# A change to a kernel

A Trainium2 kernel in raw Bass. Each change is traced through the code before it is run; then its result is given, and at the end why.

## The inputs

From the reference program:

~~~python
D_MODEL = 1024
BATCH = 1
SEQ = 1024
DEPTH = 1
DEC_BATCH = 8
DEC_SEQ = 8
PAST_LEN = 256
PAGE_SIZE = 128
POOL_WIDTH = D_MODEL // 4
SGU_WIDTH = D_MODEL // 4
ATT_WIDTH = D_MODEL // 2
MIX_WIDTH = POOL_WIDTH + SGU_WIDTH + ATT_WIDTH
POOL_WINDOWS = (2, 4, 8, 16)
POOL_GROUPS = len(POOL_WINDOWS)
POOL_GROUP_DIM = POOL_WIDTH // POOL_GROUPS
POOL_WMAX = max(POOL_WINDOWS)
POOL_BUF = POOL_WMAX - 1
SGU_GROUPS = 4
SGU_GROUP_DIM = SGU_WIDTH // SGU_GROUPS
SGU_CHUNK = 128
N_HEADS = 8
HEAD_DIM = ATT_WIDTH // N_HEADS
N_KV = 2
REP = N_HEADS // N_KV
N_BRANCH = 3
CMP_BLOCK = 32
CMP_HIDDEN = 2 * HEAD_DIM
SEL_BLOCK = 64
CMP_PER_SEL = SEL_BLOCK // CMP_BLOCK
N_SEL = 16
WINDOW = 512
Q_BLOCK = 128
FORCED_SCORE = 1e4
IN_WIDTH = POOL_WIDTH + 2 * SGU_WIDTH + ATT_WIDTH + N_BRANCH * 2 * N_KV * HEAD_DIM + N_HEADS * N_BRANCH
N_BUCKETS = 32
REL_MAX_DIST = 128
N_EXPERTS = 16
N_GROUPS = 4
EXPERTS_PER_GROUP = N_EXPERTS // N_GROUPS
TOP_K = 2
D_EXPERT = 512
LN_EPS = 1e-5
~~~

The reference program's inputs, by name, type and shape:

~~~text
x_prompt: float32 [1, 1024, 1024]
x_sample: float32 [8, 8, 1024]
cache_cmp_kv: float32 [1, 20, 128, 2, 2, 64]
cache_sel_kv: float32 [1, 20, 128, 2, 2, 64]
state_win_kv: float32 [1, 8, 256, 2, 2, 64]
state_pool: float32 [1, 8, 15, 256]
page_table: int32 [8, 2]
c_prompt: float32 [1, 1024]
c_sample: float32 [8, 1024]
w_in: float32 [1, 1024, 2072]
w_out: float32 [1, 1024, 1024]
pool_w: float32 [1, 4, 64, 64]
pool_scale: float32 [1, 256]
sgu_ln_g: float32 [1, 256]
sgu_ln_b: float32 [1, 256]
sgu_w: float32 [1, 4, 128, 128]
sgu_b: float32 [1, 4, 128]
cmp_pe: float32 [1, 2, 32, 64]
cmp_w1: float32 [1, 2, 2048, 128]
cmp_w2: float32 [1, 2, 128, 64]
rel_bias: float32 [32, 8]
w_mod: float32 [1, 1024, 6144]
b_mod: float32 [1, 6144]
ln_g: float32 [1, 2, 1024]
ln_b: float32 [1, 2, 1024]
router_w: float32 [1024, 16]
router_b: float32 [16]
moe_w_gate: float32 [1, 16, 1024, 512]
moe_w_up: float32 [1, 16, 1024, 512]
moe_w_down: float32 [1, 16, 512, 1024]
~~~

## The kernel

This version passes the check below. Parts that the changes do not touch are left out, as marked.

~~~python
import math
from contextlib import ExitStack
import numpy as np
import concourse.bass as bass
from concourse import mybir
F32, F32R, BF16, I32 = mybir.dt.float32, mybir.dt.float32r, mybir.dt.bfloat16, mybir.dt.int32
ALU, ACT, AX = mybir.AluOpType, mybir.ActivationFunctionType, mybir.AxisListType
P = 128
D = 1024
KT = D // P
SEQ, NB, JS = 1024, 8, 8
NS = NB * JS
NP_TILES = SEQ // P
NT = NP_TILES + 1
TOK = SEQ + NS
PAST, PAGE = 256, 128
NPAGE = PAST // PAGE
# ... lines 18 to 20 left out
HD, NKV, REP, NH = 64, 2, 4, 8
# ... lines 22 to 25 left out
IN_W = G0 + 3 * NH
CB, NC_P, NC_S = 32, SEQ // 32, PAST // 32
WIN_TILES = 4
NBUCK = 32
TABW = 1152
NE, DE, MB = 16, 512, 128
# ... lines 32 to 37 left out
W_, MIX_ = 0, KT * IN_W
# ... lines 39 to 41 left out
VS_ = KT_ + 2 * TOK
KVR_ = VS_ + NT * 256
XH_ = KVR_ + 2 * 3 * KVW
S1_ = XH_ + 3 * D
CPH_ = S1_ + 2816
# ... lines 47 to 49 left out
PART = KT * DE
# ... lines 51 to 62 left out
    ident = np.eye(P)
# ... lines 64 to 125 left out
def allocate(c, drop, *tensors):
# ... lines 127 to 129 left out
    return [c.stacks[-1].enter_context(c.nc.sbuf_tensor(name, [P, n], kind)) for name, n, kind in tensors]
# ... lines 131 to 145 left out
def setup(nc, ctx, t):
# ... lines 147 to 149 left out
    c.psum = ctx.enter_context(nc.psum_tensor("psum", [P, 8 * 512], F32))
    c.sem = lambda name: ctx.enter_context(nc.semaphore(name))
    c.early = []
    def early_sem(name):
        c.early.append(nc.alloc_semaphore(name))
        return c.early[-1]
    c.early_sem = early_sem
    def view(off, *dims):
        n = 1
        for d in dims:
            n *= d
        assert off >= L_ or off + n <= L_
        a = c.low[:, off:off + n] if off < L_ else c.high[:, off - L_:off - L_ + n]
        names = "abcd"[:len(dims)]
        if len(dims) == 1:
            return a
        lhs = " ".join(names)
        return a.rearrange(f"p ({lhs}) -> p {lhs}", **{k: d for k, d in zip(names, dims)})
    c.view = view
    c.bank = lambda b, n=512: c.psum[:, b * 512:b * 512 + n]
    keep = c.keep
    c.ident = keep[:, 0:P]
# ... lines 172 to 174 left out
    c.page = ctx.enter_context(nc.sbuf_tensor("page", [1, NB * NPAGE], I32))
# ... lines 176 to 184 left out
    c.tab_d = nc.dram_tensor("tab_d", (NH, P, TABW), F32).ap()
# ... lines 186 to 189 left out
    c.mix = view(MIX_, KT, TOK)
    c.bias = view(L_, NH, D)
    c.qT = view(QT_, 4, TOK)
    c.kT = view(KT_, 2, TOK)
    c.vs = view(VS_, NT, 2, 2, HD)
# ... lines 195 to 226 left out
    src = c.t["w_mod"][0].rearrange("(k p) n -> p k n", p=P)[:, 4 * hh:4 * hh + 4, v * D:(v + 1) * D]
# ... lines 228 to 250 left out
    src = bass.AP(tensor=c.t["b_mod"].tensor, offset=v * D, ap=[[0, 9], [1, D]])
# ... lines 252 to 257 left out
    nc, t, sem = c.nc, c.t, c.early_sem
# ... lines 259 to 374 left out
def block_projection(c):
    nc, t, sem = c.nc, c.t, c.early_sem
# ... lines 377 to 388 left out
     link) = (sem(n) for n in (
         "xT_ready", "h_act", "h_dve", "z_ready", "z_act", "z_dve", "q_done", "q_evac", "kT_ready", "kT_evac",
         "pd_ready", "pd_evac", "po_ready", "po_evac", "sg_ready", "sgo_ready", "so_ready", "so_evac", "vn_ready",
         "st_ready", "sqrt_done", "v_copied", "sg_tmp", "vn_link"))
# ... lines 393 to 397 left out
    with nc.Block() as block:
# ... lines 399 to 616 left out
        def _(dve):
            links = [0]
            def linked(ins):
                links[0] += 1
                ins.then_inc(link, 1)
                dve.wait_ge(link, links[0])
            def h_part(i):
# ... lines 624 to 632 left out
                for k in range(KT):
                    src = c.bank(k // 4)[:, (k % 4) * P:(k % 4) * P + NS].rearrange("p (b j) -> p b j", b=NB)
                    dst = hT[i % 2][:, k, 0:NS].rearrange("p (b j) -> p b j", b=NB)
                    scale = c.modT[:, KT + k, 1:9].unsqueeze(2).to_broadcast([P, NB, JS])
# ... lines 637 to 641 left out
            for i in range(NT + 1):
                last = i - 1
# ... lines 644 to 654 left out
                if i >= 1:
# ... lines 656 to 667 left out
                    bias = c.sgu_b if last < smp else c.sgu_bS
# ... lines 669 to 693 left out
C2_ = KVR_ + 5120
NATW_ = W_ + 12480
def block_compression(c):
    nc, t, sem = c.nc, c.t, c.early_sem
    NPAIR = (SEQ + NB * PAST) // 2
    xcT = c.view(W_, 4, NPAIR)
    w1 = c.view(W_ + 4 * NPAIR, 2, CB // 2, P)
    o = W_ + 4 * NPAIR + 2 * (CB // 2) * P
# ... lines 702 to 704 left out
    pe_n = c.view(o + P, P)
    peT = c.view(o + 2 * P, 2, CB // 2)
    hid = c.view(o + 2 * P + 32, 2, 2, NC_P + NC_S * NB)
    assert o + 2 * P + 32 + 384 <= NATW_
# ... lines 709 to 715 stand in the diff
    nat_in = [sem(f"nat_in{s}") for s in range(3)]
    nt_ps, nt_ev, pe_ps, pe_ev, hid_ps, hid_ev, kc_ps, kc_ev, zeroed = (sem(n) for n in (
        "nt_ps", "nt_ev", "pe_ps", "pe_ev", "hid_ps", "hid_ev", "kc_ps", "kc_ev", "zeroed"))
    c.natw_in, c.gate_done = c.sem("natw_in"), c.sem("gate_done")
    tiles = NPAIR // P
    n_dma = [0, 0, 0]
    need = []
    for n in range(tiles):
        n_dma[n % 3] += 2 if n < 4 else 4
        need.append(16 * n_dma[n % 3])
    with nc.Block() as block:
        @block.sync
        def _(sp):
            sp.dma_start(pe_n[0:32, :], t["cmp_pe"][0].rearrange("s (c q) d -> (s c) (q d)", q=2)).then_inc(pe_in, 16)
            for n in range(tiles):
                if n >= 3:
                    sp.wait_ge(nt_ps, n - 2)
                dst = nat[n % 3]
                if n < 4:
                    src = t["o_cmp_p"][0, 0, n * 256:(n + 1) * 256].rearrange("(p q) s g d -> p q (s g) d", q=2)
                    for q in range(2):
                        sp.dma_start(dst[:, :, q, :], src[:, q]).then_inc(nat_in[n % 3], 16)
                else:
                    b = n - 4
                    for pg in range(NPAGE):
                        at = b * NPAGE + pg
                        page = sp.value_load(c.page[0:1, at:at + 1], min_val=0, max_val=t["cache_cmp_kv"].shape[1] - 1)
                        src = t["cache_cmp_kv"][0, bass.ds(page, 1)].rearrange("n (p q) s g d -> p q (n s g) d", q=2)
                        for q in range(2):
                            sp.dma_start(dst[64 * pg:64 * pg + 64, :, q, :], src[:, q]).then_inc(nat_in[n % 3], 16)
# ... lines 746 to 752 left out
        def _(pe):
# ... lines 754 to 775 left out
            for x in range(4):
                pe.matmul(c.bank(4)[32 * x:32 * x + 32, 0:HD], hid[:, 1, x % 2, 0:NC_P], w2[:, 1, :], start=True, stop=True)
            for g in range(2):
                mm = pe.matmul(c.bank(5)[0:NB * NC_S, HD * g:HD * g + HD], hid[:, 1, g, NC_P:], w2[:, 1, :],
# ... lines 780 to 782 left out
        def _(act):
# ... lines 784 to 786 left out
                               ACT.Gelu_apprx_tanh).then_inc(hid_ev, 1)
            act.activation(c.gates[:, 0:NP_TILES, :].rearrange("p a b -> p (a b)"),
                           c.gates[:, 0:NP_TILES, :].rearrange("p a b -> p (a b)"), ACT.Sigmoid).then_inc(c.gate_done, 1)
            act.activation(c.gates[0:NS, NP_TILES, :], c.gates[0:NS, NP_TILES, :], ACT.Sigmoid).then_inc(c.gate_done, 1)
# ... lines 791 to 797 stand in the diff
            for n in range(tiles):
                dve.wait_ge(nt_ps, n + 1)
                for s in range(2):
                    a = None
                    for g in range(2):
                        a = dve.tensor_tensor(
                            xcT[:, 2 * s + g, n * P:(n + 1) * P].rearrange("p (n c) -> p n c", c=CB // 2),
                            c.bank(n % 2)[:, (2 * s + g) * P:(2 * s + g + 1) * P].rearrange("p (n c) -> p n c", c=CB // 2),
                            peT[:, s, :].unsqueeze(1).to_broadcast([P, 8, CB // 2]), ALU.add)
                a.then_inc(nt_ev, 1)
            dve.wait_ge(kc_ps, 1)
            dve.wait_ge(zeroed, 1)
            dve.tensor_copy(c.kcS, c.bank(6)[:, 0:nblk])
# ... lines 811 to 817 stand in the diff
def block_decode_attention(c):
    nc, t, sem = c.nc, c.t, c.early_sem
    nat_sel = c.view(W_, NB * NPAGE, 256)
    nats = [nat_sel, c.nat_win]
    kTs = [c.view(W_ + 4096 + 2048 * s, NB, PAST) for s in range(2)]
    o = W_ + 8192
# ... lines 824 to 831 left out
    mx = c.view(o, 12); sm = c.view(o + 12, 12); cf = c.view(o + 24, 12); o += 36
    pbuf = [c.view(o + WK * s, WK) for s in range(2)]; o += 2 * WK
    pT = [c.view(o + 3 * P * s, 3, P) for s in range(2)]; o += 6 * P
# ... lines 835 to 843 left out
    with nc.Block() as block:
# ... lines 845 to 851 left out
        def _(pe):
# ... lines 853 to 869 left out
            def keys(br):
# ... lines 871 to 878 left out
            def scores(u):
                br, g, half = units[u]
                if u >= 2:
                    pe.wait_ge(s_ev, u - 1)
                if br == 1:
                    pe.wait_ge(kt_ev, 4)
                if br == 2:
                    pe.wait_ge(kt_ev, 8)
                lo = HD * g
                q = qs[lo:lo + HD, half, :]
                if br == 0:
                    pe.matmul(c.bank(u % 2)[:, 0:NS], q, c.kcS[lo:lo + HD, NC_P:], start=True, stop=True).then_inc(s_ps, 1)
                    return
                for b4 in range(4):
                    pe.matmul(c.bank(u % 2)[32 * b4:32 * b4 + 32, 0:PAST], q[:, 32 * b4:32 * b4 + 32],
                              kTs[br - 1][lo:lo + HD, 4 * half + b4, :], start=True, stop=True)
                pe.matmul(c.bank(u % 2)[:, PAST:WK], q, c.kT[lo:lo + HD, br - 1, SEQ:], start=True, stop=True).then_inc(s_ps, 1)
# ... lines 896 to 905 left out
            def values(u):
                br, g, half = units[u]
                pe.wait_ge(t_ev, u + 1)
                if u >= 2:
                    pe.wait_ge(o_ev, u - 1)
                elif u == 0:
                    pe.wait_ge(g_ev, 1)
                out = c.bank(4 + u % 2)[:, 0:HD]
                if br == 0:
                    pe.matmul(out, pT[u % 2][0:NS, 0, :], c.vcS[0:NS, g, :], start=True, stop=True).then_inc(o_ps, 1)
                    return
                pe.matmul(out, pT[u % 2][0:NS, 2, :], c.vs[0:NS, NP_TILES, br - 1, g, :], start=True, stop=False,
                          skip_group_check=True)
                for b4 in range(4):
                    for pg in range(NPAGE):
                        mm = pe.matmul(out[32 * b4:32 * b4 + 32, :], pT[u % 2][:, pg, 32 * b4:32 * b4 + 32],
                                       nats[br - 1][:, (4 * half + b4) * NPAGE + pg, P + HD * g:P + HD * g + HD],
                                       start=False, stop=(pg == NPAGE - 1), skip_group_check=True)
                mm.then_inc(o_ps, 1)
# ... lines 925 to 940 left out
        def _(act):
            for u, (br, g, half) in enumerate(units):
                w = NS if br == 0 else WK
                act.wait_ge(s_ev, u + 1)
                act.activation(pbuf[u % 2][:, 0:w], pbuf[u % 2][:, 0:w], ACT.Exp, bias=mx[:, u:u + 1], scale=-1.0,
                               accum_out=sm[:, u:u + 1]).then_inc(e_ev, 1)
        @block.vector
        def _(dve):
            links = [0]
            def linked(ins):
                links[0] += 1
                ins.then_inc(link, 1)
                dve.wait_ge(link, links[0])
# ... lines 954 to 959 left out
            for g in range(2):
                dve.wait_ge(bs_ps, g + 1)
                for half in range(2):
                    dve.tensor_copy(bS[:, g, half, 0:PAST], c.bank(6 + g)[:, 0:PAST])
                    for dst, at in ((bS[:, g, half, PAST:], PAST), (bC[:, g, half, :], 272)):
                        dst = dst.rearrange("p (b j) -> p b j", b=NB)
                        src = c.bank(6 + g)[:, at:at + JS].unsqueeze(1).to_broadcast([P, NB, JS])
# ... lines 967 to 974 left out
            for n in range(8):
                dve.wait_ge(kt_ps, n + 1)
                dst = kTs[1 - n // 4][:, :, :].rearrange("p b s -> p (b s)")[:, (n % 4) * 512:(n % 4) * 512 + 512]
                dve.tensor_copy(dst, c.bank(2 + n % 2)).then_inc(kt_ev, 1)
            def soft(u):
                br, g, half = units[u]
                w = NS if br == 0 else WK
                dve.wait_ge(s_ps, u + 1)
                if u >= 2:
                    dve.wait_ge(t_ps, u - 1)
                bias = bC if br == 0 else bS
                dve.tensor_tensor_reduce(pbuf[u % 2][:, 0:w], c.bank(u % 2)[:, 0:w], bias[:, g, half, :], -1.0, 3e38,
                                         ALU.add, ALU.min, mx[:, u:u + 1]).then_inc(s_ev, 1)
            def turned(u):
                dve.wait_ge(t_ps, u + 1)
                if u >= 2:
                    dve.wait_ge(o_ps, u - 1)
                if units[u][0] == 0:
                    dve.tensor_copy(pT[u % 2][0:NS, 0, :], c.bank(2 + u % 2)[0:NS, 0:P]).then_inc(t_ev, 1)
                else:
                    dve.tensor_copy(pT[u % 2][:, 0:2, :], c.bank(2 + u % 2)[:, 0:256].rearrange("p (a b) -> p a b", a=2))
                    dve.tensor_copy(pT[u % 2][0:NS, 2, :], c.bank(2 + u % 2)[0:NS, 256:384]).then_inc(t_ev, 1)
            def gather(u):
# ... lines 998 to 1008 left out
                a.then_inc(o_ev, 1)
                dve.wait_ge(o_ev, u + 1)
            n = len(units)
            for s in range(n + 2):
                if s < n:
                    soft(s)
                if 1 <= s <= n:
                    turned(s - 1)
# ... lines 1017 to 1019 left out
                a = dve.tensor_copy(acc2[:, :, :, d, :].rearrange("p g h d -> p (g h) d"),
                                    acc.rearrange("p g h d -> p (g h) d"))
            a.then_inc(a2_ev, 1)
            for g in range(2):
# ... lines 1024 to 1199 stand in the diff
            links = [0]
            def linked(ins):
# ... lines 1202 to 1280 stand in the diff
    return bass.AP(tensor=c.mod_d.tensor, offset=6 * D + v * D, ap=[[6 * D, NB], [0, JS], [1, D]])
def block_output(c):
    nc, t, sem = c.nc, c.t, c.sem
    o = W_ + KT * D
# ... lines 1285 to 1287 left out
    assert o + 8 * D + 24 <= MIX_
# ... lines 1289 to 1299 left out
    (o_ps, o_ev, st_ready, sq, nrm, x1_a, x1_ready, h2_ready, t_ps, t_act, t_dve, r_ps, r_ev, link, rs_done) = (
        sem(n) for n in ("oo_ps", "oo_ev", "o_st", "o_sq", "o_nrm", "x1_a", "x1_ready", "h2_ready", "ot_ps", "ot_act",
                         "ot_dve", "r_ps", "r_ev", "o_link", "rs_done"))
    wo_hi, wo_lo, mix_hi, mix_lo = (sem(n) for n in ("wo_hi", "wo_lo", "mix_hi", "mix_lo"))
    smp = NP_TILES
    with nc.Block() as block:
        @block.sync
        def _(sp):
            sp.dma_start(rw, t["router_w"].rearrange("(k p) e -> p k e", p=P)).then_inc(r_in, 16)
            sp.dma_start(c.rb, row_broadcast(t["router_b"], 0, NE)).then_inc(r_in, 16)
            for v, dst in ((2, g1), (4, sc2), (3, sh2)):
                sp.dma_start(dst, row_broadcast(c.mod_d, v * D, D)).then_inc(vec_in, 16)
            def load_x(i):
                T = tile_rows(i)
                src = t["x_prompt"][0, i * P:(i + 1) * P, :] if i < smp else t["x_sample"].rearrange("b j d -> (b j) d")
# ... lines 1315 to 1333 left out
        def _(pe):
# ... lines 1335 to 1348 left out
            def route(i):
# ... lines 1350 to 1359 left out
                pe.wait_ge(t_act, i + 1)
                pe.wait_ge(t_dve, i + 1)
# ... lines 1362 to 1372 left out
        def _(act):
            def part(i):
# ... lines 1375 to 1378 left out
                act.activation(x1[i % 2][0:T, :], t0[0:T, :], ACT.Identity, bias=nmr[0:T, :], scale=rstd[0:T, :]).then_inc(nrm, 1)
            def turned(i):
                T = tile_rows(i)
                act.wait_ge(t_ps, i + 1)
                if i >= 1:
                    act.wait_ge(r_ps, i)
                act.copy(h2T[:, 0:4, 0:T], c.bank(4).rearrange("p (k q) -> p k q", k=4)[:, :, 0:T]).then_inc(t_act, 1)
            def high_parts(i):
                T = tile_rows(i)
                if i >= 2:
# ... lines 1389 to 1395 stand in the diff
            for i in range(NT + 2):
                if i >= 2:
                    turned(i - 2)
                if i < NT:
# ... lines 1400 to 1403 left out
        def _(pool):
            pool.wait_ge(ln_in, 32)
            for i in range(NT):
                T = tile_rows(i)
                pool.wait_ge(nrm, i + 1)
                pool.tensor_tensor(x1[i % 2][0:T, :], x1[i % 2][0:T, :], lng[0:T, :], ALU.mult).then_inc(x1_a, 1)
# ... lines 1410 to 1413 left out
        def _(dve):
            links = [0]
            def linked(ins):
                links[0] += 1
                ins.then_inc(link, 1)
                dve.wait_ge(link, links[0])
# ... lines 1420 to 1450 left out
            def turned(i):
                T = tile_rows(i)
                dve.wait_ge(t_ps, i + 1)
                if i >= 1:
                    dve.wait_ge(r_ps, i)
                dve.tensor_copy(h2T[:, 4:8, 0:T], c.bank(5).rearrange("p (k q) -> p k q", k=4)[:, :, 0:T]).then_inc(t_dve, 1)
# ... lines 1457 to 1484 left out
    nc, t, sem = c.nc, c.t, c.sem
# ... lines 1486 to 1493 left out
    strict, key16, key4, limits, before, slot_n, tok_id, place_n = (
        new(*d) for d in ((P,), (NE,), (4,), (8,), (NE, NE), (MAX_SLOTS + 1,), (NT,), (P,)))
    consts = c.scratch[:, 0:off[0]]
    s, grp, y, y2, tmp, oh1, oh2, m, dest = (new(NT, NE) for _ in range(9))
# ... lines 1498 to 1505 left out
    sg, cnt_ready, cnt_ps, dest_ready, ids_ps, tab_ready, link = (
        sem(n) for n in ("sig_ready", "cnt_ready", "cnt_ps", "dest_ready", "ids_ps", "tab_ready", "r_link"))
# ... lines 1508 to 1518 left out
            def linked(ins):
                links[0] += 1
                ins.then_inc(link, 1)
                dve.wait_ge(link, links[0])
# ... lines 1523 to 1615 left out
    for (p, nk, n), name in zip(PARTS, ("moe_w_gate", "moe_w_up", "moe_w_down")):
# ... lines 1617 to 1619 left out
        src = c.t[name][0, e].rearrange("(k p) f -> p k f", p=P) if isinstance(e, int) else \
            c.t[name][0, bass.ds(e, 1)].rearrange("a (k p) f -> p (a k) f", p=P)
        dst = c.raw[:, PART * p:PART * (p + 1)].rearrange("p (k f) -> p k f", k=nk)
        sp.dma_start(dst, src).then_inc(c.raw_in[p], 16)
def block_experts(c):
    nc, t, sem = c.nc, c.t, c.sem
# ... lines 1626 to 1631 left out
        sem(n) for n in ("xb_in", "x8_ps", "x8_hi", "x8_lo", "gate8_done", "up8_done", "down8_done", "silu8", "a_ready",
                         "a_ps", "a_hi", "a_lo", "y_act", "y_dve", "y_out", "id_set", "fetches", "fill_out", "filled"))
# ... lines 1634 to 1833 left out
    nc, t, sem = c.nc, c.t, c.sem
# ... lines 1835 to 1848 left out
    b_done, d_done, y_sum, g2_done, a_done, st_ready, sq, rs_done, n_done, g_done, link = (
        sem(n) for n in ("b9_done", "d9_done", "y9_sum", "g29_done", "a9_done", "s9_ready", "s9_sq", "s9_rs", "n9_done", "g9_done", "l9"))
# ... lines 1851 to 1905 left out
            def linked(ins):
                links[0] += 1
                ins.then_inc(link, 1)
                dve.wait_ge(link, links[0])
# ... lines 1910 to 2003 left out
~~~

## The check

Each version is built for the chip and then run in the instruction-level simulator with its race detector on. The run must end, and the outputs must be finite and agree with the reference within bounds. A version can fail by a data race, a semaphore race, a deadlock, NaN or inf, wrong values, a read of memory that it has not written, or a refusal by the build. The simulator fills memory that was never written with NaN and refuses most reads of bytes that still belong to an earlier tile. The race detector takes semaphore waits and drains, with what follows from them, as order. Queue order serves between TensorE's matmuls and transposes, except in the row-tile case below; on another engine it does not order a compute instruction's write after an earlier compute instruction's read, whatever the distance. It also counts as data races, when nothing orders them, two engines on one PSUM bank and 32-partition quadrant, reads included; two matmuls from different row tiles of one tiling mode into one bank and quadrant; and two Pool instructions in which different Q7 cores both read or both write the same 16 partitions, the cores being counted from each operand's start partition. A wait on an engine's compute instruction covers its earlier compute instructions. Most reads of SBUF or PSUM bytes last written under another tensor's name are refused, padding included.

## Change 1, to the kernel above

~~~diff
--- before.py
+++ after.py
@@ -709,7 +709,7 @@
     nblk = NC_P + NC_S * NB
     c.kcS = c.view(C2_, nblk)
     c.kc_bd = c.view(C2_ + 96, 2, NC_P)
-    c.vc_bd = c.view(C2_ + 160, 4, HD)
+    c.vc2 = c.view(C2_ + 160, 2, P)
     c.vcS = c.view(C2_ + 416, 2, HD)
     c.nat_win = c.view(NATW_, NB * NPAGE, 256)
     cw_in, pe_in = sem("cw_in"), sem("pe_in")
@@ -791,7 +791,7 @@
         @block.vector
         def _(dve):
             dve.memset(c.kc_bd, 0.0)
-            dve.memset(c.vc_bd, 0.0).then_inc(zeroed, 1)
+            dve.memset(c.vc2, 0.0).then_inc(zeroed, 1)
             dve.wait_ge(pe_ps, 1)
             dve.tensor_copy(peT, c.bank(7)[:, 0:32].rearrange("p (s c) -> p s c", s=2)).then_inc(pe_ev, 1)
             dve.wait_ge(pe_ev, 1)
@@ -811,7 +811,8 @@
             for g in range(2):
                 dve.tensor_copy(c.kc_bd[HD * g:HD * g + HD, g, :], c.bank(6)[HD * g:HD * g + HD, 0:NC_P])
             for x in range(4):
-                dve.tensor_copy(c.vc_bd[32 * x:32 * x + 32, x, :], c.bank(4)[32 * x:32 * x + 32, 0:HD])
+                at = HD * (x % 2)
+                dve.tensor_copy(c.vc2[32 * x:32 * x + 32, x // 2, at:at + HD], c.bank(4)[32 * x:32 * x + 32, 0:HD])
             dve.tensor_copy(c.vcS[0:NB * NC_S, :, :], c.bank(5)[0:NB * NC_S, 0:P].rearrange("p (g d) -> p g d", g=2))\
                 .then_inc(kc_ev, 1)
             dve.wait_ge(kc_ev, 1)
@@ -1024,176 +1025,219 @@
                 for half in range(2):
                     dve.wait_ge(f_ps, 2 * g + half + 1)
                 for r in range(REP):
-                    h = REP * g + r
-                    lo = HD * (h % 2)
+                    lo = HD * g
                     src = c.bank(6 + g)[lo:lo + HD, 0:256].rearrange("p (b r j) -> p b r j", b=NB, r=REP)[:, :, r, :]
-                    dve.tensor_copy(c.mix[lo:lo + HD, 4 + h // 2, SEQ:].rearrange("p (b j) -> p b j", b=NB), src).then_inc(f_ev, 1)
+                    dve.tensor_copy(c.mix[lo:lo + HD, 4 + r, SEQ:].rearrange("p (b j) -> p b j", b=NB), src).then_inc(f_ev, 1)
             dve.wait_ge(f_ev, 8)
 def retire_early_semaphores(c):
     c.nc.clear_and_free_semaphores(c.early)
     c.nc.all_engine_barrier()
 def block_prompt_attention(c):
     nc, t, sem = c.nc, c.t, c.sem
-    NU = 16 * NP_TILES
+    NPAIR = 8 * NP_TILES
     c.w_out = c.view(W_, KT, D)
-    kz = c.view(W_ + KT * D, 2, NKV, SEQ)
-    pb = [c.view(KVR_ + D * s, D) for s in range(3)]
-    pT = [c.view(KVR_ + D * (3 + s), KT, P) for s in range(2)]
+    o = W_ + KT * D
+    pb = [c.view(o + 2 * D * s, 2, D) for s in range(3)]
+    o += 6 * D
+    bias_w = c.view(o, NH, P)
+    cf_wide = [c.view(o + D + 512 * s, NH, HD) for s in range(2)]
+    assert o + 2 * D <= W_ + KT * IN_W
+    pT = [c.view(KVR_ + 2 * D * s, 2, KT, P) for s in range(2)]
     o = C2_ + 544
-    oa = c.view(o, NH, HD)
-    pc, pcT, tmp = c.view(o + 512, NH, NC_P), c.view(o + 768, 2, P), c.view(o + 1024, NH, HD)
+    cfT = [c.view(o + 512 * s, 512) for s in range(2)]
+    pc, pcT = c.view(o + 1024, NH, NC_P), c.view(o + 1280, 2, P)
     o += 1536
-    mx, sm, cf = c.view(o, 3), c.view(o + 4, 16), c.view(o + 20, NH)
-    cm, cs = c.view(o + 28, NH), c.view(o + 36, NH)
-    assert o + 44 <= C2_ + 2304
+    mx, sm, cf = c.view(o, 6), c.view(o + 6, 16), [c.view(o + 22 + NH * s, NH) for s in range(2)]
+    cm, cs = c.view(o + 38, NH), c.view(o + 46, NH)
+    assert o + 54 <= C2_ + 2304
     edge_f = c.view(CPH_ + 1072, P)
-    edge = c.view(CPH_ + 1200, HD).bitcast(BF16)
-    ident_b = c.view(CPH_ + 1264, HD).bitcast(BF16)
-    (s_ps, s_ev, e_ev, t_ps, t_dve, t_act, v_ps, o_ev, cs_ps, cs_ev, ce_ev, cn_ev, co_ps, co_ev, edge_set,
-     link, zero_set) = (sem(n) for n in ("ps_ps", "ps_ev", "pexp_ev", "pt_ps", "pt_dve", "pt_act", "pv_ps", "po_ev", "cs_ps", "cs_ev",
-                               "ce_ev", "cn_ev", "co_ps", "co_ev", "edge_set", "p_link", "pc_zero"))
-    c.w_out_in, kz_done = sem("w_out_in"), sem("kz_done")
-    def unit(s):
-        i, br, slot = s // 16, s % 16 // 8, s % 8
+    (s_ps, s_ev, e_ev, t_ps, r_dve, r_act, v_ps, o_ev, cs_ev, ce_ev, cn_ev, cf_ev, wide, window_set, link, zero_set) = (
+        sem(n) for n in ("ps_ps", "ps_ev", "pexp_ev", "pt_ps", "pr_dve", "pr_act", "pv_ps", "po_ev", "cs_ev", "ce_ev",
+                         "cn_ev", "cf_ev", "cf_wide", "window_set", "p_link", "pc_zero"))
+    c.w_out_in = c.sem("w_out_in")
+    def pair(p):
+        i, br, j = p // 8, p % 8 // 4, p % 4
         k0 = max(0, i - WIN_TILES) if br else 0
-        return i, br, slot // 2, slot % 2, k0, i + 1 - k0
-    turns, number = [], {}
-    for s in range(NU + 2):
-        if 0 <= s - 2 < NU:
-            turns.append(("unit", s - 2))
-        if s < NU and s % 16 == 6 and s >= 16:
-            turns.append(("result", s // 16 - 1))
-        if s < NU and s % 16 == 8:
-            turns.append(("compressed", s // 16))
-    turns.append(("result", NP_TILES - 1))
-    for n, what in enumerate(turns):
-        number[what] = n
-    def by_act(what):
-        return what[0] == "unit" and unit(what[1])[5] > 4
-    act_before = [sum(by_act(w) for w in turns[:n]) for n in range(len(turns) + 1)]
+        return i, br, j, k0, i + 1 - k0
+    def pieces(p):
+        i, br, j, k0, nk = pair(p)
+        if nk <= 4:
+            return ((0, nk),)
+        return ((0, nk - 4), (nk - 4, 4))
+    first_piece = [sum(len(pieces(n)) for n in range(p)) for p in range(NPAIR + 1)]
+    number, by_act = {}, []
+    def turn_number(what, on_act):
+        number[what] = len(by_act)
+        by_act.append(on_act)
+    for p in range(NPAIR + 4):
+        if 0 <= p - 2 < NPAIR:
+            for g in range(2):
+                for n in range((pair(p - 2)[4] + 3) // 4):
+                    turn_number(("pair", p - 2, g, n), n == 0)
+        if p < NPAIR and p % 8 == 1:
+            turn_number(("c_scores", p // 8), False)
+        if p < NPAIR and p % 8 == 3:
+            turn_number(("c_turn", p // 8), False)
+        if p < NPAIR and p % 8 == 4:
+            turn_number(("c_values", p // 8), True)
+        if 0 <= p - 3 < NPAIR and (p - 3) % 4 == 3:
+            turn_number(("scale", (p - 3) // 4), True)
+    act_upto = [sum(by_act[:n]) for n in range(len(by_act) + 1)]
+    dve_upto = [n - act_upto[n] for n in range(len(by_act) + 1)]
+    def turn_bank(what):
+        return c.bank(4 + number[what] % 2)
+    def last_turn(p):
+        return number["pair", p, 1, (pair(p)[4] + 3) // 4 - 1]
     with nc.Block() as block:
         @block.sync
         def _(sp):
-            sp.dma_start(c.w_out, t["w_out"][0].rearrange("(k p) n -> p k n", p=P)).then_inc(c.w_out_in, 16)
+            rows = t["w_out"][0]
+            sp.dma_start(c.w_out[:, 0:4, :], rows[0:512].rearrange("(k p) n -> p k n", p=P)).then_inc(c.w_out_in, 16)
+            for g in range(NKV):
+                src = rows[512 + 256 * g:768 + 256 * g].rearrange("(j d) n -> d j n", d=HD)
+                sp.dma_start(c.w_out[HD * g:HD * g + HD, 4:8, :], src).then_inc(c.w_out_in, 16)
         @block.tensor
         def _(pe):
             def bank_free(what):
-                n = number[what]
-                if n:
-                    pe.wait_ge(t_dve, n)
-                    if act_before[n]:
-                        pe.wait_ge(t_act, act_before[n])
-            def scores(s):
-                i, br, j, g, k0, nk = unit(s)
-                if s >= 2:
-                    pe.wait_ge(s_ev, s - 1)
-                if s % 16 == 0:
-                    pe.wait_ge(kz_done, 4 * (i + 1))
-                base = (s % 2) * 1024
-                edge_here = br == 1 and i >= WIN_TILES
-                for c0 in range(0, nk * P, 512):
-                    w = min(512, nk * P - c0)
-                    masked = edge_here and c0 == 0
-                    mm = pe.matmul(c.psum[:, base + c0:base + c0 + w], c.qT[:, j, i * P:(i + 1) * P],
-                                   kz[:, br, g, k0 * P + c0:k0 * P + c0 + w], start=True, stop=not masked)
-                    if masked:
-                        if s == 16 * WIN_TILES + 8:
-                            pe.wait_ge(edge_set, 2)
-                        mm = pe.matmul(c.psum[:, base:base + P], ident_b, edge, start=False, stop=True)
+                n = number[what] - 2
+                if n < 0:
+                    return
+                if by_act[n]:
+                    pe.wait_ge(r_act, act_upto[n + 1])
+                else:
+                    pe.wait_ge(r_dve, dve_upto[n + 1])
+            def scores(p, m):
+                i, br, j, k0, nk = pair(p)
+                at, n = pieces(p)[m]
+                q = first_piece[p] + m
+                if q >= 2:
+                    pe.wait_ge(s_ev, 2 * (q - 1))
+                for g in range(2):
+                    rows = slice(HD * g, HD * g + HD)
+                    keys = slice((k0 + at) * P, (k0 + at + n) * P)
+                    mm = pe.matmul(c.bank(2 * g + q % 2)[:, 0:n * P], c.qT[rows, j, i * P:(i + 1) * P], c.kT[rows, br, keys],
+                                   start=True, stop=True)
                 mm.then_inc(s_ps, 1)
-            def turn(s):
-                nk = unit(s)[5]
-                pe.wait_ge(e_ev, s + 1)
-                bank_free(("unit", s))
+            def turn(p, g, n):
+                what = ("pair", p, g, n)
+                if n == 0:
+                    pe.wait_ge(e_ev, 2 * p + g + 1)
+                bank_free(what)
+                for k in range(4 * n, min(4 * n + 4, pair(p)[4])):
+                    mm = pe.transpose(turn_bank(what)[:, (k - 4 * n) * P:(k - 4 * n + 1) * P], pb[p % 3][:, g, k * P:(k + 1) * P], c.ident)
+                mm.then_inc(t_ps, 1)
+            def values(p):
+                i, br, j, k0, nk = pair(p)
+                last = last_turn(p) + 1
+                pe.wait_ge(r_act, act_upto[last])
+                if nk > 4:
+                    pe.wait_ge(r_dve, dve_upto[last])
+                if j == 0 and i >= 1:
+                    pe.wait_ge(o_ev, 2 * (i - 1) + br + 1)
                 for k in range(nk):
-                    mm = pe.transpose(c.psum[:, 2048 + k * P:2048 + (k + 1) * P], pb[s % 3][:, k * P:(k + 1) * P], c.ident)
-                mm.then_inc(t_ps, 1)
-            def values(s):
-                i, br, j, g, k0, nk = unit(s)
-                pe.wait_ge(t_dve, number["unit", s] + 1)
-                if nk > 4:
-                    pe.wait_ge(t_act, act_before[number["unit", s] + 1])
-                if s % 8 == 0:
-                    if br == 0 and i >= 1:
-                        pe.wait_ge(o_ev, 2 * i - 1)
-                    if br == 1:
-                        pe.wait_ge(co_ev, i + 1)
-                slot = s % 8
-                for k in range(nk):
-                    mm = pe.matmul(c.bank(6 + br)[:, slot * HD:(slot + 1) * HD], pT[s % 2][:, k, :], c.vs[:, k0 + k, br, g, :],
-                                   start=(k == 0), stop=(k == nk - 1))
+                    for g in range(2):
+                        mm = pe.matmul(c.bank(6 + br)[HD * g:HD * g + HD, j * P:(j + 1) * P], c.vs[:, k0 + k, br, g, :],
+                                       pT[p % 2][:, g, k, :], start=(k == 0), stop=(k == nk - 1))
                 mm.then_inc(v_ps, 1)
             def compressed_scores(i):
-                if i >= 1:
-                    pe.wait_ge(o_ev, 2 * i)
+                what = ("c_scores", i)
+                bank_free(what)
                 for j in range(REP):
-                    mm = pe.matmul(c.bank(7)[:, 64 * j:64 * j + 64], c.qT[:, j, i * P:(i + 1) * P],
+                    mm = pe.matmul(turn_bank(what)[:, 64 * j:64 * j + 64], c.qT[:, j, i * P:(i + 1) * P],
                                    c.kc_bd.rearrange("p g n -> p (g n)"), start=True, stop=True)
-                mm.then_inc(cs_ps, 1)
+                mm.then_inc(t_ps, 1)
             def compressed_turn(i):
+                what = ("c_turn", i)
                 pe.wait_ge(cn_ev, i + 1)
-                bank_free(("compressed", i))
+                bank_free(what)
                 flat = pc.rearrange("p h n -> p (h n)")
                 for m in range(2):
-                    mm = pe.transpose(c.bank(4)[:, m * P:(m + 1) * P], flat[:, m * P:(m + 1) * P], c.ident)
+                    mm = pe.transpose(turn_bank(what)[:, m * P:(m + 1) * P], flat[:, m * P:(m + 1) * P], c.ident)
                 mm.then_inc(t_ps, 1)
             def compressed_values(i):
-                pe.wait_ge(t_dve, number["compressed", i] + 1)
-                for m in range(2):
-                    mm = pe.matmul(c.bank(7)[:, 256 * m:256 * m + 256], pcT[:, m, :], c.vc_bd.rearrange("p x d -> p (x d)"),
-                                   start=True, stop=True)
-                mm.then_inc(co_ps, 1)
-            def result_turn(i):
-                pe.wait_ge(o_ev, 2 * i + 2)
-                bank_free(("result", i))
-                flat = oa.rearrange("p h d -> p (h d)")
+                what = ("c_values", i)
+                pe.wait_ge(r_dve, dve_upto[number["c_turn", i] + 1])
+                bank_free(what)
+                for j in range(REP):
+                    mm = pe.matmul(turn_bank(what)[:, j * P:(j + 1) * P], c.vc2[:, j % 2, :], pcT[:, j // 2, :], start=True, stop=True)
+                mm.then_inc(t_ps, 1)
+            def scale_turn(b):
+                what = ("scale", b)
+                pe.wait_ge(wide, b + 1)
+                bank_free(what)
+                flat = cf_wide[b % 2].rearrange("p h d -> p (h d)")
                 for m in range(4):
-                    mm = pe.transpose(c.bank(4)[:, m * P:(m + 1) * P], flat[:, m * P:(m + 1) * P], c.ident)
+                    mm = pe.transpose(turn_bank(what)[:, m * P:(m + 1) * P], flat[:, m * P:(m + 1) * P], c.ident)
                 mm.then_inc(t_ps, 1)
-            for s in range(NU + 3):
-                i, r = s // 16, s % 16
-                if 0 <= s - 2 < NU:
-                    turn(s - 2)
-                if s < NU:
-                    scores(s)
-                    if r == 5:
-                        compressed_scores(i)
-                    if r == 6 and i >= 1:
-                        result_turn(i - 1)
-                    if r == 8:
-                        compressed_turn(i)
-                    if r == 9:
-                        compressed_values(i)
-                if s >= 3:
-                    values(s - 3)
-            result_turn(NP_TILES - 1)
+            for p in range(NPAIR + 4):
+                n_turn = (pair(p - 2)[4] + 3) // 4 if 0 <= p - 2 < NPAIR else 0
+                n_piece = len(pieces(p)) if p < NPAIR else 0
+                if n_turn:
+                    turn(p - 2, 0, 0)
+                if n_piece:
+                    scores(p, 0)
+                if n_turn == 2:
+                    turn(p - 2, 0, 1)
+                if n_turn:
+                    turn(p - 2, 1, 0)
+                if n_piece == 2:
+                    scores(p, 1)
+                if n_turn == 2:
+                    turn(p - 2, 1, 1)
+                if p < NPAIR and p % 8 == 1:
+                    compressed_scores(p // 8)
+                if p < NPAIR and p % 8 == 3:
+                    compressed_turn(p // 8)
+                if p < NPAIR and p % 8 == 4:
+                    compressed_values(p // 8)
+                if 0 <= p - 3 < NPAIR:
+                    values(p - 3)
+                    if (p - 3) % 4 == 3:
+                        scale_turn((p - 3) // 4)
         @block.gpsimd
         def _(pool):
-            for i in range(NP_TILES):
-                tile = slice(i * P, (i + 1) * P)
-                for g in range(NKV):
-                    own, other = slice(HD * g, HD * g + HD), slice(HD - HD * g, 2 * HD - HD * g)
-                    pool.memset(kz[other, :, g, tile], 0.0).then_inc(kz_done, 1)
-                    pool.tensor_copy(kz[own, :, g, tile], c.kT[own, :, tile]).then_inc(kz_done, 1)
+            pool.tensor_tensor(bias_w, c.bias[:, :, 384:512], edge_f.unsqueeze(1).to_broadcast([P, NH, P]), ALU.add).then_inc(window_set, 1)
+            for b in range(2 * NP_TILES):
+                pool.wait_ge(cf_ev, b + 1)
+                if b >= 2:
+                    pool.wait_ge(t_ps, number["scale", b - 2] + 1)
+                pool.tensor_copy(cf_wide[b % 2], cf[b % 2].unsqueeze(2).to_broadcast([P, NH, HD])).then_inc(wide, 1)
         @block.scalar
         def _(act):
-            for s in range(NU + 2):
-                if s >= 2 and by_act(("unit", s - 2)):
-                    u = s - 2
-                    nk = unit(u)[5]
-                    act.wait_ge(t_ps, number["unit", u] + 1)
-                    act.wait_ge(v_ps, u - 1)
-                    act.copy(pT[u % 2][:, 4:nk, :].rearrange("p k q -> p (k q)"), c.bank(5)[:, 0:(nk - 4) * P]).then_inc(t_act, 1)
-                if s < NU:
-                    i, br, j, g, k0, nk = unit(s)
-                    act.wait_ge(s_ev, s + 1)
-                    if i >= 1:
-                        act.wait_ge(o_ev, 2 * (i - 1) + br + 1)
-                    act.activation(pb[s % 3][:, 0:nk * P], pb[s % 3][:, 0:nk * P], ACT.Exp, bias=mx[:, s % 3:s % 3 + 1],
-                                   scale=-1.0, accum_out=sm[:, s % 16:s % 16 + 1]).then_inc(e_ev, 1)
-                if s < NU and s % 16 == 5:
-                    n = 4 * (s // 16 + 1)
-                    act.wait_ge(cs_ev, s // 16 + 1)
+            for p in range(NPAIR + 4):
+                if p >= 7 and p % 4 == 3:
+                    b = (p - 7) // 4
+                    what = ("scale", b)
+                    act.wait_ge(t_ps, number[what] + 1)
+                    if b >= 2:
+                        act.wait_ge(o_ev, b - 1)
+                    act.copy(cfT[b % 2], turn_bank(what)).then_inc(r_act, 1)
+                if p < NPAIR and p % 8 == 5:
+                    what = ("c_values", p // 8)
+                    act.wait_ge(t_ps, number[what] + 1)
+                    act.copy(c.mix[:, 4:8, p // 8 * P:(p // 8 + 1) * P], turn_bank(what).rearrange("p (j q) -> p j q", j=REP)).then_inc(r_act, 1)
+                if 0 <= p - 2 < NPAIR:
+                    nk = pair(p - 2)[4]
+                    n = min(4, nk)
+                    if p >= 4:
+                        act.wait_ge(v_ps, p - 3)
+                    for g in range(2):
+                        what = ("pair", p - 2, g, 0)
+                        act.wait_ge(t_ps, number[what] + 1)
+                        act.copy(pT[p % 2][:, g, 0:n, :].rearrange("p k q -> p (k q)"), turn_bank(what)[:, 0:n * P]).then_inc(r_act, 1)
+                if p < NPAIR:
+                    i, br, j, k0, nk = pair(p)
+                    if j == 0 and i >= 1:
+                        act.wait_ge(cf_ev, 2 * (i - 1) + br + 1)
+                    for g in range(2):
+                        act.wait_ge(s_ev, 2 * (first_piece[p + 1] - 1) + g + 1)
+                        x = pb[p % 3][:, g, 0:nk * P]
+                        slot = 8 * br + 2 * j + g
+                        at = 2 * (p % 3) + g
+                        act.activation(x, x, ACT.Exp, bias=mx[:, at:at + 1], scale=-1.0, accum_out=sm[:, slot:slot + 1]).then_inc(e_ev, 1)
+                if p < NPAIR and p % 8 == 1:
+                    n = 4 * (p // 8 + 1)
+                    act.wait_ge(cs_ev, p // 8 + 1)
                     act.activation(pc[:, :, 0:n], pc[:, :, 0:n], ACT.Exp).then_inc(ce_ev, 1)
         @block.vector
         def _(dve):
@@ -1202,79 +1246,95 @@
                 links[0] += 1
                 ins.then_inc(link, 1)
                 dve.wait_ge(link, links[0])
-            def soft(s):
-                i, br, j, g, k0, nk = unit(s)
-                w = nk * P
-                dve.wait_ge(s_ps, s + 1)
-                if s >= 3:
-                    dve.wait_ge(t_ps, number["unit", s - 3] + 1)
-                dve.tensor_tensor_reduce(pb[s % 3][:, 0:w], c.psum[:, (s % 2) * 1024:(s % 2) * 1024 + w],
-                                         c.bias[:, 4 * g + j, D - w:D], -1.0, 3e38, ALU.add, ALU.min,
-                                         mx[:, s % 3:s % 3 + 1]).then_inc(s_ev, 1)
-            def turned(what, dst, src):
+            def soft(p, m):
+                i, br, j, k0, nk = pair(p)
+                at, n = pieces(p)[m]
+                q = first_piece[p] + m
+                dve.wait_ge(s_ps, q + 1)
+                if p >= 3 and m == 0:
+                    dve.wait_ge(t_ps, last_turn(p - 3) + 1)
+                masked = br == 1 and i >= WIN_TILES and at == 0
+                if masked and p == 8 * WIN_TILES + 4:
+                    dve.wait_ge(window_set, 1)
+                for g in range(2):
+                    h = 4 * g + j
+                    k = D - (nk - at) * P
+                    bias = bias_w[:, h, :] if masked else c.bias[:, h, k:k + n * P]
+                    least = mx[:, 2 * (p % 3) + g:2 * (p % 3) + g + 1]
+                    if m:
+                        dve.wait_ge(s_ev, 2 * q + g - 1)
+                    dve.tensor_tensor_reduce(pb[p % 3][:, g, at * P:(at + n) * P], c.bank(2 * g + q % 2)[:, 0:n * P], bias, -1.0,
+                                             least if m else 3e38, ALU.add, ALU.min, least).then_inc(s_ev, 1)
+            def turned(p, g):
+                what = ("pair", p, g, 1)
+                n = pair(p)[4] - 4
                 dve.wait_ge(t_ps, number[what] + 1)
-                dve.tensor_copy(dst, src).then_inc(t_dve, 1)
+                if p >= 2 and g == 0:
+                    dve.wait_ge(v_ps, p - 1)
+                dve.tensor_copy(pT[p % 2][:, g, 4:4 + n, :], turn_bank(what)[:, 0:n * P].rearrange("p (k q) -> p k q", k=n)).then_inc(r_dve, 1)
             def weighted(out, sums, i, br):
                 linked(dve.tensor_scalar(out, sums, 1e-30, None, ALU.max))
                 linked(dve.reciprocal(out, out))
                 gate = c.gates[:, i, :].rearrange("p (g j r) -> p j g r", g=2, j=4)[:, :, :, br]
-                linked(dve.tensor_tensor(out.rearrange("p (j g) -> p j g", g=2), out.rearrange("p (j g) -> p j g", g=2), gate, ALU.mult))
-            def branch_result(i, br):
-                weighted(cf, sm[:, 8 * br:8 * br + 8], i, 1 + br)
-                dve.wait_ge(v_ps, 16 * i + 8 * br + 8)
-                linked(dve.tensor_tensor(tmp, c.bank(6 + br).rearrange("p (h d) -> p h d", d=HD),
-                                         cf.unsqueeze(2).to_broadcast([P, NH, HD]), ALU.mult))
-                if br == 0:
-                    dve.wait_ge(co_ev, i + 1)
-                o = oa.rearrange("p (g j) d -> p j g d", g=2)
-                dve.tensor_tensor(o, o, tmp.rearrange("p (j g) d -> p j g d", g=2), ALU.add).then_inc(o_ev, 1)
-                dve.wait_ge(o_ev, 2 * i + br + 1)
+                return dve.tensor_tensor(out.rearrange("p (j g) -> p j g", g=2), out.rearrange("p (j g) -> p j g", g=2), gate, ALU.mult)
+            def branch_scale(b):
+                i, br = b // 2, b % 2
+                dve.wait_ge(e_ev, 8 * (b + 1))
+                weighted(cf[br], sm[:, 8 * br:8 * br + 8], i, 1 + br).then_inc(cf_ev, 1)
+            def branch_result(b):
+                i, br = b // 2, b % 2
+                dve.wait_ge(r_act, act_upto[number["scale", b] + 1])
+                dve.wait_ge(v_ps, 4 * b + 4)
+                linked(dve.tensor_tensor(cfT[br], c.bank(6 + br), cfT[br], ALU.mult))
+                if br == 1:
+                    dve.wait_ge(o_ev, b)
+                out = c.mix[:, 4:8, i * P:(i + 1) * P]
+                dve.tensor_tensor(out, out, cfT[br].rearrange("p (j q) -> p j q", j=REP), ALU.add).then_inc(o_ev, 1)
             def compressed_soft(i):
                 n = 4 * (i + 1)
                 x0 = 927 - P * i
-                dve.wait_ge(cs_ps, i + 1)
-                if i >= 1:
-                    dve.wait_ge(t_ps, number["compressed", i - 1] + 1)
+                what = ("c_scores", i)
+                dve.wait_ge(t_ps, number[what] + 1)
                 view = pc[:, :, 0:n].rearrange("p (j g) n -> p j g n", g=2)
-                linked(dve.tensor_tensor(view, c.bank(7)[:, 0:256].rearrange("p (j g n) -> p j g n", j=4, g=2)[:, :, :, 0:n],
-                                         c.bias[:, :, x0:x0 + 32 * (n - 1) + 1:32].rearrange("p (g j) n -> p j g n", g=2), ALU.add))
+                dve.tensor_tensor(view, turn_bank(what)[:, 0:256].rearrange("p (j g n) -> p j g n", j=4, g=2)[:, :, :, 0:n],
+                                  c.bias[:, :, x0:x0 + 32 * (n - 1) + 1:32].rearrange("p (g j) n -> p j g n", g=2), ALU.add).then_inc(r_dve, 1)
+                dve.wait_ge(r_dve, dve_upto[number[what] + 1])
                 linked(dve.tensor_reduce(cm, pc[:, :, 0:n], AX.X, ALU.max))
                 linked(dve.tensor_scalar(cm, cm, -1e29, None, ALU.max))
                 dve.tensor_tensor(pc[:, :, 0:n], pc[:, :, 0:n], cm.unsqueeze(2).to_broadcast([P, NH, n]), ALU.subtract).then_inc(cs_ev, 1)
+            def compressed_weights(i):
+                n = 4 * (i + 1)
                 dve.wait_ge(ce_ev, i + 1)
                 linked(dve.tensor_reduce(cs, pc[:, :, 0:n], AX.X, ALU.add))
-                weighted(cs, cs, i, 0)
+                linked(weighted(cs, cs, i, 0))
                 dve.tensor_tensor(pc[:, :, 0:n], pc[:, :, 0:n], cs.unsqueeze(2).to_broadcast([P, NH, n]), ALU.mult).then_inc(cn_ev, 1)
             dve.memset(pc, 0.0).then_inc(zero_set, 1)
-            dve.tensor_copy(edge, edge_f).then_inc(edge_set, 1)
-            dve.tensor_copy(ident_b, c.ident).then_inc(edge_set, 1)
             dve.wait_ge(zero_set, 1)
-            for s in range(NU + 3):
-                i, r = s // 16, s % 16
-                if 0 <= s - 2 < NU:
-                    u = s - 2
-                    n = min(4, unit(u)[5])
-                    if u >= 2:
-                        dve.wait_ge(v_ps, u - 1)
-                    turned(("unit", u), pT[u % 2][:, 0:n, :], c.bank(4)[:, 0:n * P].rearrange("p (k q) -> p k q", k=n))
-                if s < NU:
-                    soft(s)
-                    if r == 5:
-                        compressed_soft(i)
-                    if r == 6 and i >= 1:
-                        turned(("result", i - 1), c.mix[:, 4:8, (i - 1) * P:i * P], c.bank(4).rearrange("p (m q) -> p m q", m=4))
-                    if r == 8:
-                        turned(("compressed", i), pcT, c.bank(4)[:, 0:256].rearrange("p (m q) -> p m q", m=2))
-                    if r == 9:
-                        dve.wait_ge(co_ps, i + 1)
-                        if i >= 1:
-                            dve.wait_ge(t_ps, number["result", i - 1] + 1)
-                        dve.tensor_copy(oa.rearrange("p (g j) d -> p j g d", g=2),
-                                        c.bank(7).rearrange("p (j g d) -> p j g d", j=4, g=2)).then_inc(co_ev, 1)
-                if s >= 3 and (s - 3) % 8 == 7:
-                    branch_result((s - 3) // 16, (s - 3) % 16 // 8)
-            turned(("result", NP_TILES - 1), c.mix[:, 4:8, SEQ - P:SEQ], c.bank(4).rearrange("p (m q) -> p m q", m=4))
-            dve.wait_ge(t_dve, len(turns))
+            for p in range(NPAIR + 4):
+                i, r = p // 8, p % 8
+                n_piece = len(pieces(p)) if p < NPAIR else 0
+                two = 0 <= p - 2 < NPAIR and pair(p - 2)[4] > 4
+                if n_piece:
+                    soft(p, 0)
+                if two:
+                    turned(p - 2, 0)
+                if n_piece == 2:
+                    soft(p, 1)
+                if two:
+                    turned(p - 2, 1)
+                if p < NPAIR and r == 1:
+                    compressed_soft(i)
+                if p < NPAIR and r == 2:
+                    compressed_weights(i)
+                if p < NPAIR and r == 3:
+                    what = ("c_turn", i)
+                    dve.wait_ge(t_ps, number[what] + 1)
+                    dve.tensor_copy(pcT, turn_bank(what)[:, 0:256].rearrange("p (m q) -> p m q", m=2)).then_inc(r_dve, 1)
+                if p >= 4 and p % 4 == 0 and p <= NPAIR:
+                    branch_scale(p // 4 - 1)
+                if p >= 7 and p % 4 == 3:
+                    branch_result((p - 7) // 4)
+            dve.wait_ge(o_ev, 2 * NP_TILES)
 def row_broadcast(ap, offset, n, rows=P):
     return bass.AP(tensor=ap.tensor, offset=offset, ap=[[0, rows], [1, n]])
 def sample_rows(c, v):
@@ -1389,7 +1449,7 @@
                     act.wait_ge(o_ps, i - 1)
                 act.copy(mixed[i % 2][0][:, :, 0:T], c.mix[:, :, i * P:i * P + T]).then_inc(mix_hi, 1)
             high_parts(0)
-            act.wait_ge(c.w_out_in, 16)
+            act.wait_ge(c.w_out_in, 48)
             for k in range(KT):
                 act.copy(wo[0][:, k, :], c.w_out[:, k, :]).then_inc(wo_hi, 1)
             high_parts(1)
~~~

### Trace

1. Inventory, in diff order.
- Compression: `vc_bd` [4,64] becomes `vc2` [2,128] at C2_+160; its memset and four copies change.
- Decode: the `mix` row and tile become `lo = HD*g` and `4 + r`.
- Prompt setup: `kz`, `oa`, `tmp`, `edge` and `ident_b` go. `pb`, `bias_w`, `cf_wide`, `pT`, `cfT`, six `mx` and two `cf` are placed, with new semaphores.
- Sync: three `w_out` DMAs.
- PE: 64-row scores into banks 0-3, turns in banks 4/5, values into 6/7.
- Pool: `bias_w`, `cf_wide`. ACT: first-half copies, `c_values`, scale. DVE: two-piece softmax, results in `mix`.
- Output: the wait becomes 48.

2. Space. W_=0, IN_W=2072, KT*IN_W=16576. w_out ends at 8192, pb at 14336, bias_w at 15360, cf_wide at 16384, which is below 16576. pT takes KVR_..+4096, and C2_ is KVR_+5120. vc2 ends at C2_+416, where vcS starts. Scratch ends at 544+1536+54=2134 of 2304. CPH_ is KVR_+7424, equal to C2_+2304, so edge_f is clear.

3. vc2. x=2(j%2)+g. The copy puts group x%2 at rows 32x, half x//2, columns 64(x%2). `pc` is ordered (j g), so `pcT[:, j//2]` holds row block x=2(j%2)+g. For j=3: half 1, rows 64-127 contribute, output partition 64g+d. The other rows are zero from the memset, and `wait_ge(zeroed, 1)` precedes the copies.

4. Head layout. Does w_out match mix? Head 4g+j, element d sits in row 512+256g+64j+d. The DMA `"(j d) n -> d j n"` puts it at partition 64g+d, tile 4+j. Values write `HD*g` rows, columns j*P. Decode writes lo=64g, tile 4+r. Its source now reads half g for every r, where the old line read half h%2, that is both halves over r. The `acc2[:, :, :, d, :]` copies duplicate each head into both halves; the transposing lines are left out. The layouts agree. f_ev still reaches 8. Three DMAs give 48, the new wait.

5. Scores. K=64 row tiles: g=0 uses banks 0/1 only, g=1 banks 2/3 only, so two row tiles never share a bank. Piece q waits `s_ev >= 2*(q-1)`, meaning both groups of q-2 are read. DVE reads banks 0 and 2 while PE writes 1 and 3. The Trainium skill's TensorE page has matmuls completing in order, so one increment on g=1 serves both.

6. Two-piece minimum. For m=1 the initial value is `least`, written by piece q-1. Its increment is number 2(q-1)+g+1=2q+g-1, exactly the wait. ACT waits 2(first_piece[p+1]-1)+g+1, the last piece. Reuse of pb and mx at p waits for `last_turn(p-3)`; PE had waited e_ev for both groups, so the exp reads are covered. A per-partition operand as initial value is a new form; no printed line refuses it.

7. Window. Masked needs i>=4, br=1, at=0; nk=5 gives piece (0,1), k=1024-640=384, matching `c.bias[:, :, 384:512]`. The first such pair is p=36=8*4+4, where `window_set` is waited. The value is bias plus edge.

8. Does turn numbering match each queue? At step p numbering gives pair(p-2) g0n0, g0n1, g1n0, g1n1, then c_scores, c_turn, c_values, scale. PE issues exactly so, so t_ps equals number+1. ACT at p=5 does c_values(0), numbered at 4 after pair 2, then pair 3. At p=7 it does scale 0, numbered at 6 after pair 4, then pair 5. At p=67 it does scale 15, numbered at 66. DVE takes n=1 turns, then c_scores at r=1, c_turn at r=3. Both orders match, and `bank_free` waits for the reader of n-2, the bank's last use.

9. pT. ACT at p writes pair p-2 after v_ps>=p-3, so values(p-4) is finished. DVE's `turned` waits p-1 for values(p-2). Values wait r_act through both n=0 copies and r_dve for nk>4. No gap here.

10. Values in bank 6+br: for each j, g=0 starts quadrants 0-1 and g=1 quadrants 2-3. By the PSUM page of the Trainium skill, groups in different quadrants are independent. A later j's start clears bits, not finished data. Is the bank overwritten early? j=0 waits o_ev 2(i-1)+br+1, the matching branch_result.

11. Scale path. sm is reused after `cf_ev`. cf[br] is rewritten by b+2 at DVE step 4b+12; branch_result(b) at 4b+7 waited r_act for scale b, which needed PE's turn, which needed `wide` b+1, so Pool has read cf. cf_wide reuse waits t_ps of scale b-2. cfT reuse waits o_ev b-1. cf_wide is ordered (j g), so block m transposes to partition 64g+d, column m*P, matching values.

12. mix. c_values(i) is numbered at 8i+4, scale 2i at 8i+6, so the r_act wait in branch_result(2i) covers ACT's write. br=1 waits o_ev b for the previous add.

13. pc, cm, cs, pcT. `compressed_soft(i+1)` rewrites pc after DVE waited t_ps of c_turn i at step 8i+3. Its reduce waits r_dve first. cm is rewritten after the ce_ev round trip. pcT(i+1) waits a t_ps later than c_values(i). All are ordered.

14. Deadlock? Step p with nk=8: PE's turn(p-2,1,0) needs ACT's g0 copy, after exp(p-1), whose scores PE issued at p-1. turn(p-2,1,1) needs DVE `turned(p-2,0)`, after soft(p,0), whose scores PE issued just before. c_scores at 8i+1 feeds DVE in the same step, ACT's exp after it, DVE weights at 8i+2, c_turn at 8i+3. Scale turn b at 4b+6 needs cf at 4b+4. exp at j=0 needs cf_ev from four steps earlier. Values j=0 at 8i+4br+3 need branch_result from DVE step 8i+4br-1. Tail: branch_scale(15) at p=64, branch_result(15) at 67, o_ev=16. No cycle.

15. Weighing. The riskiest access is the DVE add into `mix` beside ACT's copy, closed by `act_upto[number["scale", b] + 1]`. What remains open is how the check takes the AP initial value and the interleaved groups in separate quadrants. No traced step fails, so a pass is expected.

Verdict before the run: it passes the check (chance of passing: 83 in 100).

### Result

The version passed the check. It also gave the right result on a Trainium2 chip.

## Why change 1 passed

A near version deadlocked:

~~~text
DeadlockException: Deadlock detected!
simulate(): machine quiescent with 29 timeline(s) still parked — deadlock:
  core 0 I-4207: parked on SemWait { wait: SyncWait { sync_type: semaphore, id: 127, ant_name: Some("pr_act"), wait_mode: sem_ge_imm, wait_value: Some(84), wait_reg: None }, receive_overhead_ns: 29 }
  core 0 I-5405: parked on SemWait { wait: SyncWait { sync_type: semaphore, id: 133, ant_name: Some("cf_ev"), wait_mode: sem_ge_imm, wait_value: Some(10), wait_reg: None }, receive_overhead_ns: 8 }
[cut]
~~~

From that version to this one:

~~~diff
--- before.py
+++ after.py
@@ -1213,4 +1213,8 @@
                         act.wait_ge(o_ev, b - 1)
                     act.copy(cfT[b % 2], turn_bank(what)).then_inc(r_act, 1)
+                if p < NPAIR and p % 8 == 5:
+                    what = ("c_values", p // 8)
+                    act.wait_ge(t_ps, number[what] + 1)
+                    act.copy(c.mix[:, 4:8, p // 8 * P:(p // 8 + 1) * P], turn_bank(what).rearrange("p (j q) -> p j q", j=REP)).then_inc(r_act, 1)
                 if 0 <= p - 2 < NPAIR:
                     nk = pair(p - 2)[4]
@@ -1222,8 +1226,4 @@
                         act.wait_ge(t_ps, number[what] + 1)
                         act.copy(pT[p % 2][:, g, 0:n, :].rearrange("p k q -> p (k q)"), turn_bank(what)[:, 0:n * P]).then_inc(r_act, 1)
-                if p < NPAIR and p % 8 == 5:
-                    what = ("c_values", p // 8)
-                    act.wait_ge(t_ps, number[what] + 1)
-                    act.copy(c.mix[:, 4:8, p // 8 * P:(p // 8 + 1) * P], turn_bank(what).rearrange("p (j q) -> p j q", j=REP)).then_inc(r_act, 1)
                 if p < NPAIR:
                     i, br, j, k0, nk = pair(p)
~~~

The fragile place is ACT's order of bank copies. `bank_free` waits only on a count, `r_act >= act_upto[n + 1]`, so ACT must increment `r_act` in turn-number order. `c_values` i is numbered at step 8i+4, before pair 8i+3's turns at step 8i+5. This version keeps that order: the `if p < NPAIR and p % 8 == 5:` block stands before the pair copies.

The near version copied the pair first. At i=4, pair 35 has nk=5 and four turns. PE's `turn(35, 1, 0)` waits for the g=0, n=0 copy: 71 pair copies + 5 `c_values` + 8 scales = 84, the printed `pr_act` value. ACT, having made the g=0 copy but not the `c_values` copy, stands at 83 and waits for the t_ps of that g=1 turn. The cycle closes. The `cf_ev` wait for 10 is likely Pool at b=9, a follower: the ninth scale comes at DVE step 36, the tenth at step 40.

For i below 4 the count is met by the wrong copy, so PE may overwrite the `c_values` bank before it is read. That is derived from the code; no run shows it separately. The deciding rule, a count standing for one particular copy, comes from the code; the message confirms the value.

The trace in hindsight. The forecast was right. Step 8 decided it: "ACT at p=5 does c_values(0), numbered at 4 after pair 2, then pair 3" is exactly the order that the near version broke, and step 14 closes the g=0 copy against the g=1 turn. Step 15 ranked the `mix` add as riskiest, while the near run points at the `r_act` order. Step 4 rested on left-out transposing lines for the decode halves. The result settles both doubts of step 15: the AP initial value `least` and the groups interleaved in separate quadrants are accepted and give right values, on the chip too.

To carry over. When one semaphore counts bank releases by a global turn number, list the releasing engine's copies in its own program order and check that they follow the numbering, above all at the first step where a pair grows to four turns.
